# A change to a kernel

A Trainium2 kernel in raw Bass. Each change is traced through the code before it is run; then its result is given, and at the end why.

## The inputs

From the reference program:

~~~python
D_MODEL = 1024
BATCH = 1
SEQ = 256
DEPTH = 2
N_META = 16
N_MIXERS = 2
N_A_LAYERS = (DEPTH + 1) // 2
N_B_LAYERS = DEPTH // 2
DA_HEADS = 8
DA_HEAD_DIM = D_MODEL // (2 * DA_HEADS)
DA_V_DIM = 2 * DA_HEAD_DIM
Q_BLOCK = 128
SUBLN_EPS = 1e-5
RW_HEAD_DIM = 64
RW_HEADS = D_MODEL // RW_HEAD_DIM
RW_DECAY_LORA = 64
RW_AAA_LORA = 64
RW_GATE_LORA = 160
RW_N_MIX = 6
RW_LNX_EPS = 64e-5
D_FF = 2816
N_EXPERTS = 8
TOP_K = 2
D_FF_EXPERT = 3584
LN_EPS = 1e-5
DEEPNORM_ALPHA = (2.0 * DEPTH) ** 0.25
DEEPNORM_BETA = (8.0 * DEPTH) ** -0.25
N_EVEN = (DEPTH + 1) // 2
N_ODD = DEPTH // 2
MLA_HEADS = 8
MLA_Q_RANK = 384
MLA_KV_RANK = 256
MLA_NOPE = 64
MLA_ROPE = 32
MLA_V = 64
MLA_QK = MLA_NOPE + MLA_ROPE
RET_HEADS = 8
RET_DK = 64
RET_DV = 64
RET_CHUNK = 128
RET_DECAY_BASE = 5.0
GLA_HEADS = 4
GLA_DK = 128
GLA_DV = 256
GLA_GATE_RANK = 16
GLA_TAU = 16.0
GLA_CHUNK = 64
CONV_W = 3
ROPE_THETA = 10000.0
EPS = 1e-6
EVEN_OUT = MLA_HEADS * MLA_V + RET_HEADS * RET_DV
def setup_inputs(seed=0):
    out = dict(first_inputs(seed))
    for name, value in second_inputs(seed + 1).items():
        if name != "x":
            out[name + "_2"] = value
    return out
def setup_inputs(seed=0):
    import zlib
    import numpy as np
    out = dict(_drawn_inputs(seed))
    spreads = {}
    factors = {'attn_lam_k2': 5.596,
     'attn_subln_g': 2.674,
     'rw_k_k': 3.286,
     'rw_lnx_g': 3.473,
     'rw_lnx_b': 3.015,
     'mla_q_norm_2': 8.0,
     'mla_kv_norm_2': 8.0,
     'mla_q_head_norm_2': 8.0,
     'mla_k_head_norm_2': 8.0,
     'ret_out_norm_2': 18.808,
     'mix_norm_odd_2': 2.926,
     'gla_b_gate_fwd_2': 3.871,
     'gla_b_gate_bwd_2': 3.927,
     'gla_out_norm_2': 19.209,
     'ffn_conv_b_2': 13.97,
     'ffn_norm_2': 8.0}
    for name, (base, spread) in spreads.items():
        noise = np.random.default_rng([zlib.crc32(name.encode()), seed]).standard_normal(out[name].shape)
        drawn = base * np.exp(spread * noise) if base else spread * noise
        out[name] = __import__('jax').numpy.asarray(drawn.astype(out[name].dtype))
    for name, factor in factors.items():
        out[name] = (out[name] * factor).astype(out[name].dtype)
    return out
~~~

## The kernel

This version passes the check below. Parts that the changes do not touch are left out, as marked.

~~~python
import numpy as np
import concourse.bass as bass
from concourse import mybir
from contextlib import ExitStack, nullcontext
D, T0, T1, C = 1024, 272, 256, 56
FF, FE, NE = 2816, 3584, 8
ALPHA = float(4.0 ** 0.25)
LAM_INIT = 0.8 - 0.6 * float(np.exp(0.0))
BW = 3072
RING = 3
SLOTS = 2
PIECE = 1024
# ... lines 13 to 219 left out
    def on(self, *key):
        self.n += 1
        if key:
            assert self.at.setdefault(key, self.n) == self.n, key
        return self.sem, 1
# ... lines 225 to 234 left out
    def wait_ge(self, *events):
        for sem, v in events:
            if v > self.past.get(id(sem), 0):
                self.eng.wait_ge(sem, v)
                self.past[id(sem)] = v
# ... lines 240 to 271 left out
def split_plan(blocks):
    flat = [(t, bi, x) for bi, (b, _) in enumerate(blocks) for t, x in b]
    high, low, slot, before = {}, {}, {}, {}
# ... lines 275 to 280 left out
    def piece(turn):
# ... lines 282 to 285 left out
        high.setdefault(turn, []).append((bi, p))
# ... lines 287 to 322 left out
    return flat, high, low, slot, before
def build(nc, x_d, ws_d, par_d, con_d, dis_d, scn_d, rel_d, ow_d, moe_d, pos_d, out_d):
    fp32, i32, u32, f32r = mybir.dt.float32, mybir.dt.int32, mybir.dt.uint32, mybir.dt.float32r
    ALU, ACT, AX = mybir.AluOpType, mybir.ActivationFunctionType, mybir.AxisListType
    MUL, ADD, SUB, MAXO, MINO = ALU.mult, ALU.add, ALU.subtract, ALU.max, ALU.min
    ctx = ExitStack()
    with ctx:
# ... lines 330 to 360 left out
        ps_t = ctx.enter_context(nc.psum_tensor("ps", [128, 8, 512], fp32))
        PS = ps_t[:, :, :]
# ... lines 363 to 379 left out
        def f32(v):
            return v.bitcast(fp32)
# ... lines 382 to 406 left out
        def split_high(w, e, turn, *free, pieces=range(3)):
            for bi, p in high_at.get(turn, ()):
# ... lines 409 to 412 left out
                e.activation(sh[slot_of[bi]][:, c], ring[:, bi % RING, c], ACT.Copy).then_inc(*ac.on("high", bi, p))
        def split_low(w, e, turn, *free, pieces=range(3)):
            for bi, p in low_at.get(turn, ()):
                if p in pieces:
                    c, s = piece_of(bi, p), slot_of[bi]
                    w.wait_ge(ac["high", bi, p], *slot_free(bi), *free)
                    e.tensor_tensor(sl[s][:, c], ring[:, bi % RING, c], f32(sh[s][:, c]), SUB).then_inc(*dv.on("low", bi, p))
# ... lines 420 to 436 left out
        def high_part(e, x, k, src):
            n = src.shape[1]
            e.activation(x.h[:, k:k + n, :], src, ACT.Copy).then_inc(*ac.on("high", x.name, k))
        def low_part(w, e, x, k, src):
            n = src.shape[1]
            w.wait_ge(ac["high", x.name, k], dv.now())
            e.tensor_tensor(x.l[:, k:k + n, :], src, f32(x.h[:, k:k + n, :]), SUB).then_inc(*dv.on("low", x.name, k))
# ... lines 444 to 520 left out
        def layer_norm_dve(w, e, key, src, dst, small, T, x, then=None):
            b = psum[key, "mean"]
            w.wait_ge(pe[key, "mean"], dv.now())
            for k in range(0, 8, 2):
                pair = src[:, k:k + 2, :]
                e.tensor_tensor(pair, pair, bc(PS[:, b, None, 0:T], 2, T), SUB).then_inc(*dv.on(key, "centred", k))
# ... lines 527 to 681 left out
        def attention_dve(w, e):
# ... lines 683 to 713 left out
            e.tensor_tensor(lam[:, 4:5], lam[:, 3:4], lam[:, 2:3], SUB).then_inc(*dv.on())
# ... lines 715 to 828 left out
        def hidden(key, T):
            return [v[:, :].rearrange("p (n t) -> p n t", t=T) for v in hid[key]]
        class Hidden:
            def __init__(self, key, T, lows=None):
                self.name, self.lows = key, lows or po
                self.h, self.l = hidden(key, T)
            def ready(self, k):
                return self.lows["hidden", self.name, k]
        def hidden_pool(w, e, H, f, src, ready):
            w.wait_ge(ready, ac["hidden", H.name, f])
            e.tensor_tensor(H.l[:, f, :], src, f32(H.h[:, f, :]), SUB).then_inc(*po.on("hidden", H.name, f))
# ... lines 840 to 848 left out
        def ffn_act(w, e):
            w.wait_ge(*bar("attention"))
            for n, i in enumerate(tiles["ffn_gu"]):
                f, s = n // 2, f_sg[n // 2 % 2]
                split_high(w, e, i)
                if n % 2 == 0:
                    w.wait_ge(pe["ffn_gu", n], *([po["hidden", "ffn", f - 2]] if f > 1 else []))
                    e.activation(s[:, 0, :], PS[:, psum["ffn_gu", n], 0:T0], ACT.Sigmoid).then_inc(*ac.on("ffn sigmoid", f))
                else:
                    w.wait_ge(dv["ffn product", f])
                    e.activation(H_ffn.h[:, f, :], s[:, 1, :], ACT.Copy).then_inc(*ac.on("hidden", "ffn", f))
# ... lines 860 to 863 left out
        def ffn_dve(w, e):
# ... lines 865 to 867 left out
            e.tensor_tensor(own_share, own_share, par("mu10"), SUB).then_inc(*dv.on("own share"))
            for n, i in enumerate(tiles["ffn_gu"]):
                f, s, b = n // 2, f_sg[n // 2 % 2], psum["ffn_gu", n]
                split_low(w, e, i)
                if n % 2 == 0:
                    w.wait_ge(ac["ffn sigmoid", f], *([po["hidden", "ffn", f - 2]] if f > 1 else []))
                    e.tensor_tensor(s[:, 1, :], PS[:, b, 0:T0], s[:, 0, :], MUL).then_inc(*dv.on())
                else:
                    w.wait_ge(pe["ffn_gu", n], dv.now())
                    e.tensor_tensor(s[:, 1, :], s[:, 1, :], PS[:, b, 0:T0], MUL).then_inc(*dv.on("ffn product", f))
# ... lines 878 to 886 left out
        def ffn_pool(w, e):
            w.wait_ge(*bar("attention"))
            for f in range(len(tiles["ffn_gu"]) // 2):
                hidden_pool(w, e, H_ffn, f, f_sg[f % 2][:, 1, :], dv["ffn product", f])
# ... lines 891 to 977 left out
        def project_dve(w, e):
# ... lines 979 to 982 left out
            e.tensor_tensor(DP[:, :, 1:T0], X[:, :, 0:T0 - 1], X[:, :, 1:T0], SUB).then_inc(*dv.on())
            e.tensor_scalar(DN[:, :, T0 - 1:T0], X[:, :, T0 - 1:T0], -1.0, None, MUL).then_inc(*dv.on())
            e.tensor_tensor(DN[:, :, 0:T0 - 1], X[:, :, 1:T0], X[:, :, 0:T0 - 1], SUB).then_inc(*dv.on("differences"))
# ... lines 986 to 1036 left out
        def late_act(w, e):
            for _ in range(3):
                yield
            for n, r in enumerate((128, 32)):
                w.wait_ge(pe["lg", n])
                e.activation((HG, HG2[0:32])[n], PS[0:r, psum["lg", n], 0:T0], ACT.Sigmoid).then_inc(*ac.on("lg", n))
# ... lines 1043 to 1275 left out
        def scan_act(w, e):
            w.wait_ge(IN_SCN, IN_PAR)
            def steps(n):
                d = dirs[n]
                for hf in range(2):
                    d0 = slice(4 * hf, 4 * hf + 4)
                    t1, t2, cum = d.t1[hf], d.t2[hf], d.AR[:, 0, d0, :]
                    for name, dst, bias in (("w2", t1, f"w0{n}"), ("a2", t2, f"a0{n}")):
                        for i in range(4):
                            w.wait_ge(pe[name, n, hf, i])
                            e.activation(dst[:, i, :], PS[:, psum[name, n, hf, i], 0:T0], ACT.Sigmoid, bias=par(bias)[:, 4 * hf + i:4 * hf + i + 1]).then_inc(
                                *ac.on("sigmoid", name, n, hf, i))
# ... lines 1288 to 1345 left out
            def bonus():
                for k in range(8):
                    for n, v in ((0, VV[:, k, :]), (1, va1)):
                        w.wait_ge(pe["out a", n, k], dv["prepared", 1, 1], *([dv["out b", k - 1]] if n and k else []))
                        e.activation(v, PS[:, psum["out a", n, k], 0:T0], ACT.Sigmoid, bias=par(f"a0{n}")[:, k:k + 1]).then_inc(*ac.on("out a", n, k))
# ... lines 1351 to 1367 left out
        def scan_dve(w, e):
# ... lines 1369 to 1372 left out
            def steps(n):
                d = dirs[n]
                for hf in range(2):
# ... lines 1376 to 1379 left out
                    for i in range(4):
# ... lines 1381 to 1383 left out
                        w.wait_ge(ac["sigmoid", "w2", n, hf, i])
# ... lines 1385 to 1387 left out
                    e.tensor_tensor(t1, A, t1, SUB).then_inc(*dv.on("shifted", n, hf))
                    yield
                    w.wait_ge(ac["sigmoid", "a2", n, hf, 3])
# ... lines 1391 to 1457 left out
                            e.tensor_tensor(d.S, d.S, decay, MUL).then_inc(*dv.on("S", *u))
                        else:
                            e.tensor_tensor(pairs(d.S), eights(b), pairs(decay), MUL).then_inc(*dv.on("S", *u))
# ... lines 1461 to 1579 left out
        NF = FE // 128
        NU = NE * NF
# ... lines 1582 to 1590 left out
        iota, before, ones = (m_con[:, mc[n][0]:mc[n][0] + 128] for n in ("iota", "lt", "ones"))
# ... lines 1592 to 1600 left out
        sg_few = [take(3, 128) for _ in range(2)]
# ... lines 1602 to 1608 left out
        H_moe = Hidden("moe", T)
# ... lines 1610 to 1678 left out
        def router_dve(w, e):
            def by_token_low(j):
                b = psum["by token", j]
                w.wait_ge(ac["by token", j])
                e.tensor_tensor(by_token(xl, j).rearrange("p (n c) -> p n c", n=2), PS[:, b:b + 2, :],
                                f32(by_token(xh, j)).rearrange("p (n c) -> p n c", n=2), SUB).then_inc(*dv.on("by token", j))
# ... lines 1685 to 1691 left out
            e.tensor_tensor(lg, lg, bc(s1[:, 0:2, None], 2, 8), SUB).then_inc(*dv.on("logits less max"))
# ... lines 1693 to 1702 left out
                e.tensor_tensor(gq[:, j], pj, pe_, ALU.is_gt).then_inc(*dv.on())
                e.tensor_tensor(g2[:, j], pj, pe_, ALU.is_equal).then_inc(*dv.on())
                w.wait_ge(dv.now(), IN_CON)
                e.tensor_tensor(g2[:, j], g2[:, j], con("before").rearrange("p (e j) -> p e j", e=8), MUL).then_inc(*dv.on())
                w.wait_ge(dv.now())
                e.tensor_tensor(gq[:, j], gq[:, j], g2[:, j], ADD).then_inc(*dv.on())
            w.wait_ge(dv.now())
            e.tensor_reduce(s8, gq, AX.X, ADD).then_inc(*dv.on())
            w.wait_ge(dv.now())
            e.tensor_scalar(s8, s8, 2.0, None, ALU.is_lt).then_inc(*dv.on())
            w.wait_ge(dv.now())
            e.tensor_tensor(gt, s8, lg, MUL).then_inc(*dv.on())
            w.wait_ge(dv.now())
            e.tensor_reduce(s1[:, 0:2], gt, AX.X, ADD).then_inc(*dv.on())
            w.wait_ge(dv.now())
            e.reciprocal(s1[:, 2:4], s1[:, 0:2]).then_inc(*dv.on())
            w.wait_ge(dv.now())
            e.tensor_tensor(gt, gt, bc(s1[:, 2:4, None], 2, 8), MUL).then_inc(*dv.on("gates"))
            by_token_low(0)
            w.wait_ge(pe["places"])
            e.tensor_copy(m_pos, PS[:, psum["places"], 0:24]).then_inc(*dv.on())
            psum.gone["places",] = [dv.now()]
            w.wait_ge(dv.now())
            e.scalar_tensor_tensor(out=place, in0=m_pos[:, 0:16].rearrange("p (j e) -> p j e", j=2), scalar=1.0, in1=s8, op0=ADD, op1=MUL).then_inc(*dv.on())
            e.tensor_reduce(s1[:, 4:5], m_pos[:, 16:24], AX.X, MAXO).then_inc(*dv.on())
            w.wait_ge(dv.now())
            e.tensor_scalar(place, place, -1.0, None, ADD).then_inc(*dv.on())
            w.wait_ge(dv.now())
            choose_dve(w, e, dv, 0)
            dv.mark("chosen")
            by_token_low(1)
            e.tensor_scalar(flag_t[:, :], s1[:, 4:5], 128.0, None, ALU.is_le).then_inc(*dv.on())
            for i, (a, z) in enumerate(SLICES):
                w.wait_ge(ac["moe high", i])
                e.tensor_tensor(sl[0][:, a:z], raw(0)[:, a:z], f32(sh[0][:, a:z]), SUB).then_inc(s_fp if i == 2 else s_fd, 1)
            b = psum["gathered",]
            w.wait_ge(ac["gathered high"])
            e.tensor_tensor(routed(0)[1], PS[:, b:b + 2, :], f32(routed(0)[0]), SUB).then_inc(*dv.on("gathered low"))
            psum.gone["gathered",] = [dv.now()]
            dv.mark("router")
        def router_act(w, e):
            w.wait_ge(dv["logits less max"])
            e.activation(lg, lg, ACT.Exp).then_inc(*ac.on("router exp"))
            for j in range(2):
                src = PS[:, psum["by token", j]:psum["by token", j] + 2, :]
                w.wait_ge(pe["by token", j], pe["after", "rw_o"])
                e.activation(by_token(xh, j).rearrange("p (n c) -> p n c", n=2), src, ACT.Copy).then_inc(*ac.on("by token", j))
            for i, (a, z) in enumerate(SLICES):
                w.wait_ge(loaded_moe(0, i), pe["block", flat[tiles["rw_o"][-1]][1]])
                e.activation(sh[0][:, a:z], raw(0)[:, a:z], ACT.Copy).then_inc(*ac.on("moe high", i))
            for j in range(2):
                src = PS[:, psum["by token", j]:psum["by token", j] + 2, :]
                w.wait_ge(dv["by token", j])
                e.activation(YA[:, j, :].rearrange("p (n c) -> p n c", n=2), src, ACT.Copy, scale=ALPHA).then_inc(*ac.on())
                psum.gone["by token", j] = [ac.now()]
            w.wait_ge(pe["gathered"])
            e.activation(routed(0)[0], PS[:, psum["gathered",]:psum["gathered",] + 2, :], ACT.Copy).then_inc(*ac.on("gathered high"))
            ac.mark("router")
        def router_pool(w, e):
            w.wait_ge(*bar("out"))
            e.dma_start(m_con, moe_d).then_inc(s_in["moe"], 16)
            po.mark("router")
        pf, vf, af, of = few_of
        def few_pe(w, e):
            def choose(x):
                w.wait_ge(*([vf["chosen", x], af["choice turned", x - 1]] if x else []))
                for j in range(2):
                    tr(e, PS[:, 3, 128 * j:128 * j + 128], f32(sel[x % 2][:, j, :]))
                for j in range(2):
                    last = e.matmul(PS[:, 3, 256:257], f32(sel[x % 2][:, j, :]), gt[:, j, x:x + 1], start=j == 0, stop=j == 1)
                last.then_inc(*pf.on("choice turned", x))
            def gather(x):
                w.wait_ge(vf["chosen", x], *([vf["x low", x - 1]] if x > 1 else []), *([vf["scattered", x - 3, 1]] if x > 2 else []))
                gather_pe(e, 6, x).then_inc(*pf.on("gathered", x))
            def up(u, half):
                wh, wl = gate_up(u)
                b, x = u % 2, u // NF
                h, l = gathered(x)
                w.wait_ge((s_fd, 2 * u + half + 1), *([vf["x low", x]] if x else []), *([vf["product", u - 2]] if u > 1 else []))
                for k in range(4 * half, 4 * half + 4):
                    last = mm3(e, PS[:, b, 0:256], h[:, k, :], l[:, k, :], wh[:, k, :], wl[:, k, :], k == 0, k == 7)
                last.then_inc(*pf.on("up", u, half))
            def turn(u):
                w.wait_ge(vf["product", u], *([vf["hidden", u - 2]] if u > 1 else []))
                tr(e, PS[:, 2, 128 * (u % 2):128 * (u % 2) + 128], sg_few[u % 2][:, 2, :]).then_inc(*pf.on("turned", u))
            def down(u):
                x, f = divmod(u, NF)
                wh, wl = down_few(u)
                w.wait_ge(vf["hidden", u], (s_fp, u + 1), *([vf["kept", x - 1]] if x and f == 0 else []))
                for n in range(2):
                    q = slice(512 * n, 512 * n + 512)
                    last = mm3(e, PS[:, 4 + n, :], H_moe.h[:, u % 3, 0:128], H_moe.l[:, u % 3, 0:128], wh[:, q], wl[:, q], f == 0, f == NF - 1)
                last.then_inc(*pf.on("down", u))
            def scatter(x, j):
                b = scatter_banks(x, j)
                w.wait_ge(vf["kept", x], af["choice turned", x])
                if b == 6:
                    w.wait_ge(vf["scattered", x, 0] if j else vf["x low", x + 2] if x + 2 < NE else vf["scattered", x - 1, 1])
                for n in range(2):
                    q = slice(512 * n, 512 * n + 512)
                    for k, v in enumerate(OE):
                        last = e.matmul(PS[:, b + n, :], GT[x % 2][:, 128 * j:128 * j + 128], v[:, q], start=k == 0, stop=k == 1)
                last.then_inc(*pf.on("scattered", x, j))
            for u in range(NU + 2):
# ... lines 1807 to 1816 stand in the diff
                    down(u - 2)
                if u < NU:
                    if x and f in (5, 8):
                        scatter(x - 1, int(f == 8))
                    if f == 12:
                        choose(x)
            for j in range(2):
                scatter(NE - 1, j)
        def few_act(w, e):
            def choose(x):
                w.wait_ge(pf["choice turned", x], *([pf["scattered", x - 2, 1]] if x > 1 else []))
                e.activation(GT[x % 2], PS[:, 3, 0:256], ACT.Copy).then_inc(*af.on())
                e.activation(gate_of[x % 2], PS[:, 3, 256:257], ACT.Copy).then_inc(*af.on("choice turned", x))
            def gather(x):
                w.wait_ge(pf["gathered", x], *([pf["up", NF * (x - 1) - 1, 1]] if x > 1 else []))
                e.activation(routed(x)[0], PS[:, 6:8, :], ACT.Copy).then_inc(*af.on("x high", x))
            def high(u, i):
                if u < NU:
                    a, z = SLICES[i]
                    if i < 2:
                        out, free = sh[u % 3][:, a:z], [pf["up", u - 3, 1]] if u > 2 else []
                    else:
                        out, free = down_few(u)[0], [pf["down", u - 4]] if u > 3 else []
                    w.wait_ge(loaded_moe(u, i), *free)
                    e.activation(out, raw(u)[:, a:z], ACT.Copy).then_inc(*af.on("high", u, i))
            def kept(x):
                w.wait_ge(pf["down", NF * (x + 1) - 1], af["choice turned", x], *([pf["scattered", x - 1, 1]] if x else []))
                e.activation(OE[0].rearrange("p (n c) -> p n c", n=2), PS[:, 4:6, :], ACT.Identity, scale=gate_of[x % 2]).then_inc(*af.on("kept", x))
            for u in range(NU + 1):
                x, f = divmod(u, NF)
# ... lines 1847 to 1860 stand in the diff
                if x < NE and f == 13:
                    choose(x)
            kept(NE - 1)
        def few_dve(w, e):
            def choose(x):
                w.wait_ge(*([pf["choice turned", x - 2]] if x > 1 else []))
                choose_dve(w, e, vf, x)
                vf.mark("chosen", x)
            def gather(x):
                h, l = routed(x)
                w.wait_ge(af["x high", x])
                e.tensor_tensor(l, PS[:, 6:8, :], f32(h), SUB).then_inc(*vf.on("x low", x))
            def low(u, i):
                if u < NU:
                    a, z = SLICES[i]
                    h, l = (v[u % 3][:, a:z] for v in (sh, sl)) if i < 2 else down_few(u)
                    w.wait_ge(af["high", u, i], (s_fd, 2), (s_fp, 1))
                    e.tensor_tensor(l, raw(u)[:, a:z], f32(h), SUB).then_inc(s_fd if i < 2 else s_fp, 1)
            def kept(x):
                w.wait_ge(af["kept", x])
                v = [t.rearrange("p (n c) -> p n c", n=2) for t in OE]
                e.scalar_tensor_tensor(out=v[1], in0=PS[:, 4:6, :], scalar=gate_of[x % 2], in1=f32(v[0]), op0=MUL, op1=SUB).then_inc(*vf.on("kept", x))
            def scatter(x, j):
                b = scatter_banks(x, j)
                y = YA[:, j, :].rearrange("p (n c) -> p n c", n=2)
                w.wait_ge(pf["scattered", x, j])
                e.tensor_tensor(y, y, PS[:, b:b + 2, :], ADD).then_inc(*vf.on("scattered", x, j))
            choose(1)
            for u in range(NU + 1):
                x, f = divmod(u, NF)
# ... lines 1891 to 1900 stand in the diff
                    w.wait_ge(af["sigmoid", u])
# ... lines 1902 to 1907 stand in the diff
                if x and f in (6, 9) and u < NU:
                    scatter(x - 1, int(f == 9))
                if x + 2 < NE and f == 22:
                    choose(x + 2)
            kept(NE - 1)
            for j in range(2):
                scatter(NE - 1, j)
        def few_pool(w, e):
            pass
        pm, vm, am, om = many_of
        def many_pe(w, e):
            xm_h, xm_l = (v[0][:, 0:XA].rearrange("p (k t) -> p k t", k=8) for v in (xh, xl))
            def up(u):
                b = u % 4
                wh, wl = gate_up(u)
                w.wait_ge((s_fd, 2 * u + 2), *([vm["product", u - 4]] if u > 3 else []))
                for g in range(2):
                    c = slice(128 * g, 128 * g + 128)
                    for k in range(8):
                        if u == 0:
                            w.wait_ge(vm["x low", k - k % 2])
                        last = mm3(e, PS[:, b, T * g:T * g + T], wh[:, k, c], wl[:, k, c], xm_h[:, k, :], xm_l[:, k, :], k == 0, k == 7)
                last.then_inc(*pm.on("up", u))
            def down(u):
                x, f = divmod(u, NF)
                wh, wl = down_of(u)
                i = u % NH
                w.wait_ge(om["hidden", u], (s_fp, u + 1), *([vm["summed", x - 1]] if x and f == 0 else []))
                for j in range(2):
                    c = slice(128 * j, 128 * j + 128)
                    for n in range(2):
                        q = slice(512 * n, 512 * n + 512)
                        last = mm3(e, PS[:, 4 + 2 * j + n, :], H_moe.h[:, i, c], H_moe.l[:, i, c], wh[:, q], wl[:, q], f == 0, f == NF - 1)
                last.then_inc(*pm.on("down", u))
            for u in range(NU + 1):
                if u < NU:
                    up(u)
                if u:
                    down(u - 1)
        def many_act(w, e):
            xm_h = xh[0][:, 0:XA].rearrange("p (k t) -> p k t", k=8)
            for k in range(0, 8, 2):
                e.activation(xm_h[:, k:k + 2, :], Xm[:, k:k + 2, :], ACT.Copy).then_inc(*am.on("x high", k))
            def block(u):
                for i, (a, z) in enumerate(SLICES):
                    if u < NU:
                        w.wait_ge(loaded_moe(u, i), *([pm["down", u - 3]] if u > 2 else []))
                        e.activation(sh[u % 3][:, a:z], raw(u)[:, a:z], ACT.Copy).then_inc(*am.on("high", u, i))
            for u in range(NU):
                block(u + 1)
                w.wait_ge(pm["up", u], *([vm["product", u - 2]] if u > 1 else []))
                e.activation(sg_many[u % 2][:, 0, :], PS[:, u % 4, 0:T], ACT.Sigmoid).then_inc(*am.on("sigmoid", u))
                w.wait_ge(vm["product", u], *([pm["down", u - NH]] if u >= NH else []))
                e.activation(H_moe.h[:, u % NH, :], hf_many[u % NH], ACT.Copy).then_inc(*am.on("hidden", u))
        def many_dve(w, e):
            xm_h, xm_l = (v[0][:, 0:XA].rearrange("p (k t) -> p k t", k=8) for v in (xh, xl))
            for k in range(0, 8, 2):
                w.wait_ge(am["x high", k])
                e.tensor_tensor(xm_l[:, k:k + 2, :], Xm[:, k:k + 2, :], f32(xm_h[:, k:k + 2, :]), SUB).then_inc(*vm.on("x low", k))
            def block(u):
                for i, (a, z) in enumerate(SLICES[0:2]):
                    if u < NU:
                        w.wait_ge(am["high", u, i], (s_fd, 2))
                        e.tensor_tensor(sl[u % 3][:, a:z], raw(u)[:, a:z], f32(sh[u % 3][:, a:z]), SUB).then_inc(s_fd, 1)
            for u in range(NU + 1):
                block(u + 1)
                if u < NU:
                    b, s = u % 4, sg_many[u % 2]
                    w.wait_ge(am["sigmoid", u])
                    e.tensor_tensor(s[:, 1, :], PS[:, b, 0:T], s[:, 0, :], MUL).then_inc(*vm.on())
                    w.wait_ge(vm.now(), *([om["hidden", u - NH]] if u >= NH else []))
                    e.tensor_tensor(hf_many[u % NH], PS[:, b, T:2 * T], s[:, 1, :], MUL).then_inc(*vm.on("product", u))
                if u and u % NF == 0:
                    x = u // NF - 1
                    w.wait_ge(pm["down", u - 1], vm.now())
                    for j in range(2):
                        y = YA[:, j, :].rearrange("p (n c) -> p n c", n=2)
                        src, g = PS[:, 4 + 2 * j:6 + 2 * j, :], gt[:, j, x:x + 1]
                        e.scalar_tensor_tensor(out=y, in0=src, scalar=g, in1=y, op0=MUL, op1=ADD).then_inc(*vm.on())
                    vm.mark("summed", x)
        def many_pool(w, e):
            def block(u):
                a, z = SLICES[2]
                if u < NU:
                    w.wait_ge(am["high", u, 2])
                    e.tensor_tensor(sl[u % 3][:, a:z], raw(u)[:, a:z], f32(sh[u % 3][:, a:z]), SUB).then_inc(s_fp, 1)
            for u in range(NU):
                block(u + 1)
                w.wait_ge(am["hidden", u])
                e.tensor_tensor(H_moe.l[:, u % NH, :], hf_many[u % NH], f32(H_moe.h[:, u % NH, :]), SUB).then_inc(*om.on("hidden", u))
# ... lines 1998 to 2080 left out
        class Scaled:
# ... lines 2082 to 2087 left out
            def high_act(self, w, e, k, *free):
                w.wait_ge(self.input(k), IN_PAR, *free)
                e.activation(self.x.h[:, k, :], self.src[:, k, :], ACT.Identity, scale=self.gain(k)).then_inc(*ac.on("high", self.x.name, k))
# ... lines 2091 to 2095 left out
            def part_dve(self, w, e, k):
                w.wait_ge(ac["high", self.x.name, k], self.input(k))
                e.scalar_tensor_tensor(out=self.x.l[:, k, :], in0=self.src[:, k, :], scalar=self.gain(k), in1=f32(self.x.h[:, k, :]), op0=MUL, op1=SUB).then_inc(
# ... lines 2099 to 2167 left out
        def rope(w, e, s, w4, v, h, hlf, j):
# ... lines 2169 to 2176 left out
            e.tensor_tensor(x1, p[0], p[1], SUB).then_inc(*s.on())
# ... lines 2178 to 2283 left out
        def even_act(w, e):
# ... lines 2285 to 2311 left out
            for n, i in enumerate(tiles["e_g"]):
# ... lines 2313 to 2316 left out
                e.activation(TMP[:, n, :], RG[:, n, :], ACT.Sigmoid).then_inc(*ac.on("gate", n))
# ... lines 2318 to 2412 left out
        def even_dve(w, e):
            w.wait_ge(dv.now(), IN_POS, IN_CON)
            e.tensor_copy(posf[:, 0:2], pos_t[:, 0:2]).then_inc(*dv.on())
            def angle(i):
# ... lines 2417 to 2426 left out
                e.tensor_scalar(n_, n_, 12582912.0, None, SUB).then_inc(*dv.on())
# ... lines 2428 to 2449 left out
            for n, i in enumerate(tiles["e_t"]):
# ... lines 2451 to 2455 left out
                for k in range(2):
# ... lines 2457 to 2462 left out
                    if n == 2:
# ... lines 2464 to 2468 left out
                        e.tensor_tensor(l, l, d, SUB).then_inc(*dv.on())
# ... lines 2470 to 2594 left out
        def conv(n_):
# ... lines 2596 to 2604 left out
            up, dn = f"cu{n_}", f"cd{n_}"
            def conv_pe(w, e):
                rms_norm_pe(w, e, norm.key, norm.tmp, 8, T, "o1024")
                linear_pe(w, e, up, norm.x, T)
                linear_pe(w, e, dn, H, T)
                pe.mark(stage)
            def conv_act(w, e):
                norm.scale_act(w, e)
                def finish(f):
                    w.wait_ge(dv[stage, "product", f])
                    e.activation(H.h[:, f, :], cv[f % 2], ACT.Copy).then_inc(*ac.on("hidden", stage, f))
                for n, i in enumerate(tiles[up]):
                    f, s = n // 2, n // 2 % 2
                    split_high(w, e, i)
                    if n % 2 == 0:
                        if f:
                            finish(f - 1)
                        w.wait_ge(dv[stage, "gate", f], *([dv["hidden", stage, f - 2]] if f > 1 else []))
                        e.activation(cv[s], gp[s][:, 0:256], ACT.Identity, scale=par(f"cw{n_}0")[:, f:f + 1]).then_inc(*ac.on(stage, "tap", f))
                    else:
                        w.wait_ge(pe[up, n])
                        e.activation(ub[s], PS[:, psum[up, n], 0:T], ACT.Copy).then_inc(*ac.on(stage, "up", f))
                        psum.gone[up, n] = [ac.now()]
                        w.wait_ge(dv[stage, "convolved", f])
                        e.activation(sg[s], cv[s], ACT.Sigmoid, bias=par(f"cb{n_}")[:, f:f + 1]).then_inc(*ac.on(stage, "sigmoid", f))
# ... lines 2630 to 2635 left out
            def conv_dve(w, e):
# ... lines 2637 to 2640 left out
                def finish(f):
                    s = f % 2
                    w.wait_ge(ac[stage, "sigmoid", f])
                    e.scalar_tensor_tensor(out=cv[s], in0=cv[s], scalar=par(f"cb{n_}")[:, f:f + 1], in1=sg[s], op0=ADD, op1=MUL).then_inc(*dv.on())
                    w.wait_ge(dv.now())
                    e.tensor_tensor(cv[s], cv[s], ub[s], MUL).then_inc(*dv.on(stage, "product", f))
                def hidden_dve(f):
                    w.wait_ge(ac["hidden", stage, f])
                    e.tensor_tensor(H.l[:, f, :], cv[f % 2], f32(H.h[:, f, :]), SUB).then_inc(*dv.on("hidden", stage, f))
                for n, i in enumerate(tiles[up]):
                    f, s = n // 2, n // 2 % 2
                    split_low(w, e, i)
                    if n % 2 == 0:
                        if f:
                            finish(f - 1)
                        w.wait_ge(pe[up, n], dv.now())
                        e.tensor_tensor(gp[s][:, 1:257], PS[:, psum[up, n], 0:T], scale, MUL).then_inc(*dv.on(stage, "gate", f))
                        psum.gone[up, n] = [dv.now()]
# ... lines 2659 to 2808 left out
        def odd_act(w, e):
# ... lines 2810 to 2813 left out
            for n in range(2):
                w.wait_ge(dv["o_a", n])
                e.activation(x_lr.h[0:16, n, :], ga[0:16, n, :], ACT.Copy).then_inc(*ac.on("high", "low rank", n))
# ... lines 2817 to 2877 left out
            e.activation(gate_sg, RGo, ACT.Sigmoid).then_inc(*ac.on("gate sigmoid"))
# ... lines 2879 to 2893 left out
        def odd_dve(w, e):
# ... lines 2895 to 2909 left out
            def cumulated(n):
                w.wait_ge(ac["decay log", n])
                e.scalar_tensor_tensor(out=LA[n], in0=LA[n], scalar=0.0, in1=Exs[n], op0=ALU.min, op1=SUB).then_inc(*dv.on())
# ... lines 2913 to 2927 left out
            for n in range(2):
                w.wait_ge(ac["high", "low rank", n])
                e.tensor_tensor(x_lr.l[0:16, n, :], ga[0:16, n, :], f32(x_lr.h[0:16, n, :]), SUB).then_inc(*dv.on("low", "low rank", n))
# ... lines 2931 to 2944 left out
            for n in range(2):
# ... lines 2946 to 2949 left out
                e.tensor_tensor(c4(Exs[n]), bc(c4(Bcs[n])[:, :, la:la + 1], 16, 64), c4(Bcs[n]), SUB).then_inc(*dv.on("gla exponent 1", n))
                split_low(w, e, og[n])
            for n in range(2):
# ... lines 2953 to 2955 left out
                e.tensor_tensor(c4(Bcs[n]), c4(Bcs[n]), bc(mid[:, :, None], 16, 64), SUB).then_inc(*dv.on())
# ... lines 2957 to 2987 left out
            w.wait_ge(ac["gate sigmoid"])
# ... lines 2989 to 3017 left out
        def pe_program(w, e):
# ... lines 3019 to 3024 left out
            experts(w, e, pe, few_pe, pf, many_pe, pm)
# ... lines 3026 to 3030 left out
        def dve_program(w, e):
# ... lines 3032 to 3037 left out
            experts(w, e, dv, few_dve, vf, many_dve, vm)
# ... lines 3039 to 3043 left out
        def act_program(w, e):
# ... lines 3045 to 3050 left out
            experts(w, e, ac, few_act, af, many_act, am)
# ... lines 3052 to 3151 left out
~~~

## The check

Each version is built for the chip and then run in the instruction-level simulator with its race detector on. The run must end, and the outputs must be finite and agree with the reference within bounds. A version can fail by a data race, a semaphore race, a deadlock, NaN or inf, wrong values, a read of memory that it has not written, or a refusal by the build. The simulator fills memory that was never written with NaN and refuses most reads of bytes that still belong to an earlier tile.

## Change 1, to the kernel above

~~~diff
--- before.py
+++ after.py
@@ -1807,10 +1807,9 @@
                 x, f = divmod(u, NF)
                 if u < NU:
                     up(u, 0)
+                    up(u, 1)
                 if 0 < u <= NU:
                     turn(u - 1)
-                if u < NU:
-                    up(u, 1)
                 if x + 1 < NE and f == 2:
                     gather(x + 1)
                 if u > 1:
@@ -1847,14 +1846,14 @@
                 if x and f == 2:
                     kept(x - 1)
                 high(u + 1, 0)
+                high(u + 1, 1)
+                if u < NU:
+                    w.wait_ge(pf["up", u, 1], *([vf["product", u - 2]] if u > 1 else []))
+                    e.activation(sg_few[u % 2][:, 0, :], PS[:, u % 2, 0:128], ACT.Sigmoid).then_inc(*af.on("sigmoid", u))
                 if u:
                     w.wait_ge(pf["turned", u - 1], *([pf["down", u - 4]] if u > 3 else []))
                     e.activation(H_moe.h[:, (u - 1) % 3, 0:128], PS[:, 2, 128 * ((u - 1) % 2):128 * ((u - 1) % 2) + 128], ACT.Copy).then_inc(
                         *af.on("hidden", u - 1))
-                high(u + 1, 1)
-                if u < NU:
-                    w.wait_ge(pf["up", u, 1], *([vf["product", u - 2]] if u > 1 else []))
-                    e.activation(sg_few[u % 2][:, 0, :], PS[:, u % 2, 0:128], ACT.Sigmoid).then_inc(*af.on("sigmoid", u))
                 high(u + 1, 2)
                 if x + 1 < NE and f == 3:
                     gather(x + 1)
@@ -1891,10 +1890,6 @@
                 low(u + 1, 0)
                 if x and f == 2:
                     kept(x - 1)
-                if u:
-                    w.wait_ge(af["hidden", u - 1])
-                    e.tensor_tensor(H_moe.l[:, (u - 1) % 3, 0:128], PS[:, 2, 128 * ((u - 1) % 2):128 * ((u - 1) % 2) + 128],
-                                    f32(H_moe.h[:, (u - 1) % 3, 0:128]), SUB).then_inc(*vf.on("hidden", u - 1))
                 low(u + 1, 1)
                 if u < NU:
                     s, b = sg_few[u % 2], u % 2
@@ -1902,6 +1897,10 @@
                     e.tensor_tensor(s[:, 1, :], PS[:, b, 0:128], s[:, 0, :], MUL).then_inc(*vf.on())
                     w.wait_ge(vf.now(), *([pf["turned", u - 2]] if u > 1 else []))
                     e.tensor_tensor(s[:, 2, :], PS[:, b, 128:256], s[:, 1, :], MUL).then_inc(*vf.on("product", u))
+                if u:
+                    w.wait_ge(af["hidden", u - 1])
+                    e.tensor_tensor(H_moe.l[:, (u - 1) % 3, 0:128], PS[:, 2, 128 * ((u - 1) % 2):128 * ((u - 1) % 2) + 128],
+                                    f32(H_moe.h[:, (u - 1) % 3, 0:128]), SUB).then_inc(*vf.on("hidden", u - 1))
                 low(u + 1, 2)
                 if x + 1 < NE and f == 3:
                     gather(x + 1)
~~~

### Trace

1. Hunks in order.
   - `few_pe`: `up(u, 1)` moves ahead of `turn(u - 1)`. Banks u%2 and 2, counter pf.
   - `few_act`: `high(u + 1, 1)` and the sigmoid of u move ahead of the "hidden" copy of u-1. Touches sh, sg_few row 0, H_moe.h, banks u%2 and 2, counter af.
   - `few_dve`, two hunks: the H_moe.l subtraction for u-1 moves from before `low(u + 1, 1)` to after "product" u. Bank 2, counters vf and s_fd.
   No shape, operand or buffer is new.

2. Does a cycle arise? At u=0, PE runs both `up` halves, which need `s_fd` 1 and 2, counts that `router_dve` supplies. ACT's sigmoid 0 follows `up` 0, and DVE's product 0 follows the sigmoid.
   At u=1, `up(1, 1)` needs `s_fd` 4, and `low(1, 1)` gives it in DVE trip 0. `turn(0)` needs product 0. ACT sigmoid 1 needs only `up(1, 1)`; ACT hidden 0 needs `turned` 0. DVE product 1 needs sigmoid 1, and DVE hidden 0 then needs ACT hidden 0. All advance.
   At u=30 (x=1, f=2), `kept(0)` needs `down` 27, issued in PE trip 29 after vf hidden 27, which DVE posts in trip 28. It advances.
   At u=NU=224 only `turn(223)`, hidden 223 and `down(222)` remain; trip 225 does `down(223)`. No cycle shows in the printed lines.

3. Are the semaphore counts intact? `s_fd` still rises once for `low(u+1,0)` and then once for `low(u+1,1)`, both on DVE, so `2 * u + half + 1` keeps its meaning. `s_fp` rises in `low(u+1,2)`, still once per trip. The keyed af and vf events are read by key. Named waits follow their new positions, but an order formerly implied by an earlier event on the same counter can vanish.

4. Are the sg_few and H_moe slots safe? Product u overwrites row 2 after `pf["turned", u - 2]`; the sigmoid overwrites row 0 after `vf["product", u - 2]`. H_moe slot (u-1)%3 is rewritten after `pf["down", u - 4]`, and the H_moe.l write follows ACT hidden u-1, which carries that wait. Banks 0 and 1: `up(u)` waits for `vf["product", u - 2]`, the last reader of the bank. These close.

5. Bank 2: PE writes columns `128 * (u % 2)`, while ACT and DVE read the opposite half for the previous unit. Question: can `turn(v)` run while hidden v-1 is still being read? Its wait is `vf["product", v], *([vf["hidden", v - 2]] if u > 1 ...)`, that is, hidden v-2 only.
   Before the change, DVE trip v did hidden v-1 and then product v, so reaching product v's count included hidden v-1. That DVE subtraction itself waited on `af["hidden", v - 1]`, so both readers had finished.
   After the change, DVE trip v does product v first and hidden v-1 second. The implied order is gone.

6. Trip by hand. PE trip 1 issues `turn(0)` into bank 2, columns 0:128. PE trip 2 runs `up(2, 0)` and `up(2, 1)`, waiting for `s_fd` 6 and product 0, then `turn(1)` into bank 2, columns 128:256, waiting for product 1 alone.
   ACT trip 1 does sigmoid 1 and then the hidden 0 copy from bank 2, columns 0:128. DVE trip 1 does `low(2,1)`, product 1, then hidden 0 from the same columns. `s_fd` 6 and product 1 both come before DVE hidden 0, and product 1 depends on sigmoid 1, which precedes ACT hidden 0.

7. Could another PE wait supply the order? `down(u - 2)` in PE trip 2 waits for hidden 0, but stands after `turn(1)`. In trip 50, `turn(49)` follows `down(47)` of trip 49 and so knows hidden 47, while hidden 48 is open. At the last trip, `turn(223)` knows hidden 221 and not 222. The gather at f=2 stands after `turn` in its trip and waits on x events only. Nothing printed closes it.

8. Are disjoint columns enough? The Trainium skill's PSUM page says that two engines in one bank and 32-partition quadrant collide even at disjoint columns, and asks for guarding by bank × quadrant. Both accesses use the same partitions of bank 2, so the pair conflicts. The two `up` halves that now precede `turn` add time but no dependency.

9. Forecast: the unordered access of bank 2 by `turn(v)` against the ACT and DVE reads of hidden v-1 is the first fault, from v=1 on. Its bytes are disjoint, so wrong values are less likely than a bank-conflict report. The remaining doubt is whether the detector judges by order or only by overlap in time, since the long `up` usually lets the reads finish.

Verdict before the run: it fails with a data race (chance of passing: 22 in 100).

### Result

The version failed with a data race.

~~~text
PsumBankConflict: PSUM bank conflict (core 0): PE WRITE(ps) and the earlier DVE READ(ps) both use PSUM bank 2, partitions 0-31, and nothing orders them: the earlier instruction is DVE instruction #967 and engine PE is only synchronized with DVE instructions through #966.
Prior Instruction I-38880 : DVE TensorTensor wait:S[s_few_act]>=8 out=[dt.float32r@moe_l_set:[[768, 128], [1, 128]]] in=[dt.float32@ps_set+1024:[[4096, 128], [1, 128]], dt.float32@moe_h_set:[[768, 128], [1, 128]]] op=AluOpType.subtract  update:S[s_few_dve]++1
Current Instruction I-8881 :  PE Matmult wait:S[s_few_dve]>=6 out=[dt.float32@ps_set+1152:[[4096, 128], [1, 128]]] in=[dt.float32@con_set:[[1304, 128], [1, 128]], dt.float32@arena_moe_set+3442:[[5216, 128], [1, 128]]] start_tensor_calc=True stop_tensor_calc=True is_transpose=True tile_size=(128, 128) tile_position=(0, 0)  update:S[s_few_pe]++1
~~~

## Trying a fix

Steps 5 and 9 found it. Offsets 1152 and 1024 are bank 2's two halves: PE's `turn(1)`, with `S[s_few_dve]>=6`, knows DVE through #966, while #967 is the hidden 0 subtraction. `turn(u)` must wait for hidden u-1, which also covers ACT's read.

~~~diff
--- before.py
+++ after.py
@@ -1784,5 +1784,5 @@
                 last.then_inc(*pf.on("up", u, half))
             def turn(u):
-                w.wait_ge(vf["product", u], *([vf["hidden", u - 2]] if u > 1 else []))
+                w.wait_ge(vf["product", u], *([vf["hidden", u - 1]] if u else []))
                 tr(e, PS[:, 2, 128 * (u % 2):128 * (u % 2) + 128], sg_few[u % 2][:, 2, :]).then_inc(*pf.on("turned", u))
             def down(u):
~~~

DVE's hidden u-1 waits for ACT's hidden u-1, so one wait orders both bank 2 readers before `turn(u)`, and ACT's next read after DVE's last. No cycle: hidden u-1 needs `turned` u-1 from the PE trip before and product u, whose `up` halves precede `turn(u)`. Counts and buffers stay as they are. The remaining risk is an order through left-out lines, such as `scatter_banks` or the loads, that the old placement implied. Chance of passing: 88 in 100.

The patched version passed the check.

The run confirms that the wait clears the report, with no further fault in the check; it was not run on a chip. The patch cures the fault and keeps every moved block; `turn(u)` gives up only its overlap with the reads of hidden u-1. The "bank 2's two halves" of the cause are two 128-column blocks of a 512-column bank. The try's doubt about `scatter_banks` and the loads rests on left-out lines.

## Why change 1 failed

The rule is the one of the skill's PSUM page: guard by bank × quadrant, not by address. In the kernel before the change no wait named hidden u-1 for `turn(u)`. DVE trip u ran hidden u-1 before product u on one counter, so the wait on `vf["product", u]` carried it, and DVE's own wait on `af["hidden", u - 1]` brought in the ACT read.

On a chip the engines could overlap: the skill states that TensorE writing while VectorE reads one bank and quadrant raises `PSUM_COLLISION` even at disjoint columns, and that such reads mostly return wrong data. Whether the timing would meet there was not run.

The trace in hindsight. The forecast was right. Steps 5, 6 and 8 decided it and hold: step 5 found the lost order, step 6 reached the pair that the message names, with the right columns, and step 8 gave the rule. Step 7 misplaces `turn(223)`, which runs in trip 224 and not in the last trip, 225; the verdict does not depend on that.

The result settles the doubt in step 9: the checker reports missing order, so the long `up` before `turn` does not excuse the pair. The ACT read that the trace also lists is unordered by the same lines, but the message does not name it. No verdict in the trace rested on left-out lines.

To carry over. When a block moves past an increment on the same engine, list every wait elsewhere on that later increment and ask which ones relied on the block having finished. For PSUM, compare whole banks and quadrants, because two engines that use different column blocks of one bank in the same quadrant still need an order between them.
